# A change to a kernel

A Trainium2 kernel in raw Bass. Each change is traced through the code before it is run; then its result is given, and at the end why.

## The inputs

From the reference program:

~~~python
D_MODEL = 1024
BATCH = 1
SEQ = 256
DEPTH = 2
DEC_BATCH = 8
DEC_SEQ = 1
PAST_LEN = 2048
PAGE_SIZE = 128
N_A_LAYERS = DEPTH // 2
N_B_LAYERS = DEPTH - N_A_LAYERS
N_DENSE = (DEPTH + 1) // 2
N_MOE = DEPTH // 2
POOL_WINDOWS = (2, 4, 8, 16)
N_POOL_GROUPS = len(POOL_WINDOWS)
POOL_GROUP = D_MODEL // N_POOL_GROUPS
POOL_STATE = max(POOL_WINDOWS) - 1
ATTN_GROUPS = ((128, 1), (512, 4), (2048, 16))
N_ATTN_GROUPS = len(ATTN_GROUPS)
N_KV_HEADS = 16
HEAD_DIM = D_MODEL // N_KV_HEADS
N_Q_HEADS = N_ATTN_GROUPS * N_KV_HEADS
MAX_WINDOW = max(w for w, _ in ATTN_GROUPS)
BLK = 128
ROPE_THETA = 10000.0
D_FF = 2816
N_EXPERTS = 8
TOP_K = 2
D_FF_EXPERT = 3584
EPS = 1e-6
kernel_name = "yoco_pool_dilated_attn_step"
_drawn_inputs = setup_inputs
def setup_inputs(seed: int = 0) -> dict:
    key = jax.random.key(seed)
    ks = iter(jax.random.split(key, 48))
    D = D_MODEL
    def nrm(shape, scale=1.0):
        return scale * jax.random.normal(next(ks), shape, jnp.float32)
    def gain(shape):
        return 1.0 + 0.05 * nrm(shape)
    kv_buf = min(MAX_WINDOW, PAST_LEN)
    kv_width = N_KV_HEADS * HEAD_DIM
    return {
        "x_prompt": nrm((BATCH, SEQ, D)),
        "x_sample": nrm((DEC_BATCH, DEC_SEQ, D)),
        "state_pool": nrm((DEC_BATCH, N_A_LAYERS, POOL_STATE, D)),
        "cache_k": nrm((DEC_BATCH, kv_buf, N_KV_HEADS, HEAD_DIM)),
        "cache_v": nrm((DEC_BATCH, kv_buf, N_KV_HEADS, HEAD_DIM)),
        "c_prompt": nrm((BATCH, D)),
        "c_sample": nrm((DEC_BATCH, D)),
        "ada_mix_w": nrm((DEPTH, D, 3 * D), 0.5 * D ** -0.5),
        "ada_mix_b": nrm((DEPTH, 3 * D), 0.02),
        "g_pre_mix": gain((DEPTH, D)),
        "g_post_mix": gain((DEPTH, D)),
        "pool_w": nrm((N_A_LAYERS, N_POOL_GROUPS, POOL_GROUP, POOL_GROUP), POOL_GROUP ** -0.5),
        "pool_scale": 1.0 + 0.1 * nrm((N_A_LAYERS, D)),
        "g_kv": gain((D,)),
        "w_kv": nrm((D, 2 * kv_width), D ** -0.5),
        "w_q": nrm((N_B_LAYERS, D, N_Q_HEADS * HEAD_DIM), D ** -0.5),
        "w_o": nrm((N_B_LAYERS, kv_width, D), kv_width ** -0.5),
        "ada_ffn_w": nrm((DEPTH, D, 3 * D), 0.5 * D ** -0.5),
        "ada_ffn_b": nrm((DEPTH, 3 * D), 0.02),
        "g_pre_ffn": gain((DEPTH, D)),
        "g_post_ffn": gain((DEPTH, D)),
        "ffn_w1": nrm((N_DENSE, D, D_FF), D ** -0.5),
        "ffn_w3": nrm((N_DENSE, D, D_FF), D ** -0.5),
        "ffn_w2": nrm((N_DENSE, D_FF, D), D_FF ** -0.5),
        "router_w": nrm((N_MOE, D, N_EXPERTS), D ** -0.5),
        "router_b": nrm((N_MOE, N_EXPERTS), 0.01),
        "moe_w1": nrm((N_MOE, N_EXPERTS, D, D_FF_EXPERT), D ** -0.5),
        "moe_w3": nrm((N_MOE, N_EXPERTS, D, D_FF_EXPERT), D ** -0.5),
        "moe_w2": nrm((N_MOE, N_EXPERTS, D_FF_EXPERT, D), D_FF_EXPERT ** -0.5),
    }
def setup_inputs(seed=0):
    import zlib
    import numpy as np
    out = dict(_drawn_inputs(seed))
    spreads = {}
    factors = {'router_b': 3.006}
    for name, (base, spread) in spreads.items():
        noise = np.random.default_rng([zlib.crc32(name.encode()), seed]).standard_normal(out[name].shape)
        drawn = base * np.exp(spread * noise) if base else spread * noise
        out[name] = __import__('jax').numpy.asarray(drawn.astype(out[name].dtype))
    for name, factor in factors.items():
        out[name] = (out[name] * factor).astype(out[name].dtype)
    return out
~~~

## The kernel

This version passes the check below. Parts that the changes do not touch are left out, as marked.

~~~python
from contextlib import ExitStack
import concourse.bass as bass
from concourse import mybir
F32 = mybir.dt.float32
F32R = mybir.dt.float32r
I32 = mybir.dt.int32
ALU = mybir.AluOpType
ACT = mybir.ActivationFunctionType
X = mybir.AxisListType.X
P = 128
D = 1024
KC = D // P
T = 256
# ... lines 14 to 19 stand in the diff
H, HD = 16, 64
WIN = (2, 4, 8, 16)
STATE = 15
FF = 2816
FB = FF // P
NE = 8
# ... lines 26 to 37 left out
def _lay():
    at = 0
    for name, n in (("cos", NT), ("sin", NT), ("mask", NG * 256), ("cnt", 4 * 16), ("ident", P), ("rot", P),
                    ("before", P), ("ones", P), ("iota", SLOTS * PASSES), ("tri", NE * NE), ("eps", 1), ("slot", 4), ("head", H)):
# ... lines 42 to 52 left out
def slab_plan():
    plan = []
    ada = [[("ada", s, r, 4, c, 512) for c in range(0, 3 * D, 512) for r in (0, 4)] for s in range(4)]
    plan += ada[0] + ada[1]
    for c in range(0, FF, 256):
        plan += [("w1", 0, 0, KC, c, 256), ("w3", 0, 0, KC, c, 256)]
    for c in range(0, D, 256):
        plan += [("w2", 0, r, min(8, FB - r), c, 256) for r in range(0, FB, 8)]
    plan += ada[2]
    lin = [("wq", 0, 0, KC, c, 256) for c in range(0, NG * D, 256)]
    lin += [("wkv", 0, 0, KC, c, 256) for c in range(0, 2 * D, 256)]
    plan += lin[0:PAIRS]
    for c in range(LIN):
        plan += lin[c + PAIRS:c + PAIRS + 1]
        plan += [("ck", t, 0, 2, 0, D) for t in range(0, NB * NG, 2) if tile_at(t) // 2 == c]
    plan += [("cv", t, 0, 2, 0, D) for t in range(0, NB * NG, 2)]
    plan += [("wo", 0, 0, KC, c, 256) for c in range(0, D, 256)]
    plan += ada[3]
    return plan
def yoco_step(nc, w, o):
    plan = slab_plan()
    first = {}
    for n, item in enumerate(plan):
# ... lines 76 to 78 left out
    split = [n for n, item in enumerate(plan) if item[0] not in ("ck", "cv", "ada")]
    order = {n: i for i, n in enumerate(split)}
    firsts = {}
    for i, n in enumerate(split):
        firsts.setdefault(plan[n][:2], i)
    NSPLIT = len(split)
    ada_order = {n: i for i, n in enumerate(n for n, item in enumerate(plan) if item[0] == "ada")}
# ... lines 86 to 92 left out
    with ExitStack() as ctx:
# ... lines 94 to 104 left out
        def sem(name):
            return ctx.enter_context(nc.semaphore(name))
        wide = [ctx.enter_context(nc.psum_tensor(f"wide{i}", [P, 1024], F32)) for i in range(4)]
        bank = [wide[i // 2][:, 512 * (i % 2):512 * (i % 2 + 1)] for i in range(8)]
# ... lines 109 to 117 left out
        cos, sin, ident, rot, before, ones, iota = (cst(n) for n in ("cos", "sin", "ident", "rot", "before", "ones", "iota"))
        one1 = ones[:, 0:1]
        eps1 = cst("eps")
# ... lines 121 to 123 left out
        xT = sb("xT", [P, KC, NT])
        hT = sb("hT", [P, KC, NT])
        mT = sb("mT", [P, KC, NT])
        tT = sb("tT", [P, KC, NT])
        ada = sb("ada", [P, 4, 24, 1 + NB])
# ... lines 129 to 134 left out
        tHi = over("tHi", "tT", 0, [P, KC, NT], F32R)
        mLo = over("mLo", "mT", 0, [P, KC, NT], F32R)
        hLo = over("hLo", "hT", 0, [P, KC, NT], F32R)
        shared = sb("shared", [P, 4 * NT])
        arow = shared[:, 0:1024].rearrange("p (a n) -> p a n", a=2)
# ... lines 140 to 145 stand in the diff
        flag = sb("flag", [P, 1], I32)
        PHASE = 12840
        phase = sb("phase", [P, PHASE])
        def at(offset, *shape):
            n = 1
# ... lines 151 to 161 left out
        EXT = STATE + T
        xtok = at(0, 3, D)
        crow = at(3072, D)
        strow = at(4096, D)
# ... lines 166 to 174 left out
        pstate = at(0, D)
# ... lines 176 to 179 left out
        BLK = QEND + 2 * D
        kT = at(0, KC, NT)
        qT = at(KC * NT, NG * KC, NT)
        vtok = at(QEND, 2, D)
        ktok = at(QEND, 2, D)
        k_prod = [at(QEND + D * i, D) for i in range(2)]
        q_hi = over("q_hi", "phase", BLK, [P, D], F32R)
        rawT = at(BLK + D, 4, NT)
        rot_a = at(BLK + D + 4 * NT, NT)
        s_soft = at(BLK + D, 387)
        sm = [at(BLK + 1152 * i, NG, 384) for i in range(2)]
        woT = at(0, KC, NT)
        hflat = hT[:, :, :].rearrange("p a b -> p (a b)")
        tflat = tT[:, :, :].rearrange("p a b -> p (a b)")
        mflat = mT[:, :, :].rearrange("p a b -> p (a b)")
        vraw = hT
        q_lo = over("q_lo", "shared", 0, [P, D], F32R)
# ... lines 197 to 201 left out
        k_own = [std[:, 0:P], std[:, P:2 * P], rstd[:, 0:P]]
        s_stat = rstd[:, P:P + 4]
        pnewb = rstd[:, P + 4:2 * P + 4]
        new_rows = mflat[0:64, 0:D]
        sv_own = mflat[:, 1056:1056 + D]
# ... lines 207 to 209 left out
        htok = at(0, 3, D)
        x2tok = at(3072, 3, D)
        gtok = at(6144, 2, D)
        xe_hi = over("xe_hi", "phase", 8192, [P, KC, SLOTS], F32R)
        xe_lo = over("xe_lo", "phase", 9216, [P, KC, SLOTS], F32R)
        xg = hflat[:, 0:D]
        ye = mflat[:, 0:D]
        gsel = mflat[0:1 + NB, D:D + P]
        grow = at(10240, D)[0:1 + NB, :]
        upT_hi = [over(f"upT_hi{i}", "tT", 1024 * i, [P, 4, P], F32R) for i in range(2)]
        upT_lo = [over(f"upT_lo{i}", "tT", 1024 * i + 512, [P, 4, P], F32R) for i in range(2)]
# ... lines 221 to 237 left out
        back = ring[:, 0:3, :].rearrange("p a (b n) -> p (a b) n", n=D)
        fout = ring[:, 3:6, 0:D]
        x_rows = [nc.dram_tensor(f"x_rows{i}", (n, D), F32).ap() for i, n in enumerate(ROWS)]
        y_rows = [nc.dram_tensor(f"y_rows{i}", (n, D), F32).ap() for i, n in enumerate(ROWS)]
# ... lines 242 to 250 left out
            "in_const", "in_vec", "in_x", "in_state", "in_pool", "in_router"))
        act_step, dve_step, pool_step = sem("act_step"), sem("dve_step"), sem("pool_step")
        vec_turned, vec_read = sem("vec_turned"), sem("vec_read")
        c_silu, c_turned, c_read = sem("c_silu"), sem("c_turned"), sem("c_read")
        x_turned, x_taken = sem("x_turned"), sem("x_taken")
# ... lines 256 to 261 stand in the diff
        fup_silu, fup_done = sem("fup_silu"), sem("fup_done")
        fdn_taken = sem("fdn_taken")
        lin_raw, rot_summed, rot_done = sem("lin_raw"), sem("rot_summed"), sem("rot_done")
        kv_turned, kv_taken = sem("kv_turned"), sem("kv_taken")
        pair_ready = sem("pair_ready")
        qr_turned, qr_hi, qr_taken, picked, q_spread, k_used, k_halved, k_summed, s_turned = (sem(n) for n in (
# ... lines 268 to 292 left out
        def slab_source(item):
            name, k, r, nr, c, ncol = item
            a = {"ada": lambda: (w["ada_mix_w"], w["ada_ffn_w"])[k % 2][k // 2], "w1": lambda: w["ffn_w1"][0],
# ... lines 296 to 308 left out
        def expert_source(e, m, j, half):
            if m == 2:
                rows = slice(512 * j + 256 * half, 512 * j + 256 * (half + 1))
# ... lines 312 to 328 left out
        def _(sp):
# ... lines 330 to 335 left out
            for i, name in enumerate(("g_pre_mix", "g_post_mix", "g_pre_ffn", "g_post_ffn")):
# ... lines 337 to 342 left out
            def slab_free(m):
# ... lines 344 to 347 left out
                elif item_is(m, "ada"):
# ... lines 349 to 351 left out
            for n, item in enumerate(plan):
# ... lines 353 to 367 left out
            def experts(e, c, first=False):
                for k, (m, j, half) in enumerate(eslabs):
# ... lines 370 to 385 left out
            for q, n in enumerate((P, P, NB)):
# ... lines 387 to 391 left out
        def _(pe):
# ... lines 393 to 400 left out
            pe.transpose(bank[0][:, 0:96], vrow1[:, :], ident[0:96, 0:96])
            pe.transpose(bank[0][:, 96:176], vrow2[:, :], ident[0:80, 0:80]).then_inc(vec_turned, 1)
            pe.wait_ge(c_silu, 1)
            for k in range(KC):
                mm = pe.transpose(bank[1][:, 9 * k:9 * k + 9], crow[0:9, P * k:P * (k + 1)], ident[0:9, 0:9])
            mm.then_inc(c_turned, 1)
            pe.wait_ge(in_x, 32)
            for k in range(KC):
# ... lines 409 to 411 left out
                for c, n in ((0, P), (1, P), (2, NB)):
                    mm = pe.transpose(b[:, c * P:c * P + n], xtok[0:n, c, P * k:P * (k + 1)], ident[0:n, 0:n])
                mm.then_inc(x_turned, 1)
            pe.wait_ge(in_state, 16)
            for k in range(KC):
                if k >= 2:
                    pe.wait_ge(st_taken, k - 1)
                pe.transpose(bank[4 + k % 2][:, 0:120], strow[0:120, P * k:P * (k + 1)], ident[0:120, 0:120])\
# ... lines 420 to 428 left out
            def ada_product(s, j):
# ... lines 430 to 432 left out
                for half in range(2):
                    n = first[("ada", s)] + 2 * j + half
# ... lines 435 to 437 left out
                                       start=(half == 0), stop=(half == 1))
                    mm.then_inc(ada_used, 1)
                if j >= 1:
                    ada_columns(s, j - 1)
            def norm_sum(i):
# ... lines 443 to 450 stand in the diff
                for i in range(KC):
                    g, m = i // 2, i % 2
                    if i >= 2:
                        pe.wait_ge(pool_taken, i - 1)
                    for k in range(2):
                        mm = pe.matmul(bank[i % 2][:, 0:NT], poolw[:, g, k, P * m:P * (m + 1)], tT[:, 2 * g + k, :],
                                       start=(k == 0), stop=(k == 1))
                    mm.then_inc(pool_summed, 1)
                for k in range(KC):
                    mm = pe.transpose(bank[4 + k // 4][0:STATE + NB, P * (k % 4):P * (k % 4 + 1)], hT[:, k, T - STATE:NT], ident)
                mm.then_inc(ps_turned, 1)
# ... lines 462 to 529 left out
            def query_rows(g):
# ... lines 531 to 533 left out
                for j in range(KC):
                    mm = pe.matmul(bank[6 + j // 4][32 * g:32 * (g + 1), P * (j % 4):P * (j % 4 + 1)], qT[:, g * KC + j, NT - 32:NT], ident,
                                   start=True, stop=True)
                mm.then_inc(qr_turned, 1)
            def spread(t):
                g = t // NB
                rows = slice(32 * g, 32 * (g + 1))
# ... lines 541 to 565 left out
            def sample_weights():
# ... lines 567 to 571 left out
                pe.matmul(bank[5][:, 0:P], pnewb, ident, start=True, stop=True).then_inc(pn_spread, 1)
# ... lines 573 to 733 left out
            for q in range(2):
                cols = slice(512 * q, 512 * (q + 1))
                pe.matmul(bank[4 + q][:, :], gsel[:, :], grow[:, cols], start=True, stop=True)
                mm = pe.matmul(bank[6 + q][0:NB, :], ident[0:1 + NB, 1:1 + NB], grow[:, cols], start=True, stop=True)
# ... lines 738 to 740 left out
            def turn_rows(e, c, ahead):
# ... lines 742 to 744 left out
                for k in range(KC):
                    mm = pe.transpose(bank[k // 4][:, P * (k % 4):P * (k % 4 + 1)], xg[:, P * k:P * (k + 1)], ident)
                    if k % 4 == 3:
                        mm.then_inc(xe_turned, 1)
            def expert(e, c, last):
# ... lines 750 to 762 left out
                def turn(j):
                    pe.wait_ge(up_ready, count(FCH, j + 2))
                    pe.wait_ge(upT_ready, count(FCH, j + 1))
                    for i in range(4):
                        mm = pe.transpose(bank[5][:, SLOTS * i:SLOTS * (i + 1)], up[0:SLOTS, P * i:P * (i + 1)], ident[0:SLOTS, 0:SLOTS])
                    mm.then_inc(up_turned, 1)
                def down(j, between=None):
# ... lines 770 to 773 left out
                    for half in range(2):
                        hi, lo = weights(2, j, half, 2)
                        for i in range(2):
                            for q in range(2):
                                cols = slice(512 * q, 512 * (q + 1))
# ... lines 779 to 807 left out
        def _(act):
            steps = [0]
            def link(ins):
                steps[0] += 1
                ins.then_inc(act_step, 1)
                act.wait_ge(act_step, steps[0])
# ... lines 814 to 830 left out
            act.wait_ge(in_vec, 16 * 10)
            act.activation(crow[0:9, :], crow[0:9, :], ACT.Silu).then_inc(c_silu, 1)
            act.wait_ge(in_const, 32)
            act.activation(ident_r[:, :], ident, ACT.Copy)
            def norm(i, src):
                for hf, ks in enumerate(HALVES):
# ... lines 837 to 843 stand in the diff
                    act.activation(mT[:, i, :], bank[i % 2][:, 0:NT], ACT.Copy, scale=vec2[:, 72 + i:73 + i]).then_inc(pool_taken, 1)
            def pool_state_out():
                act.wait_ge(ps_turned, 1)
                for k in range(2):
                    ins = act.activation(pstate[0:STATE + NB, 512 * k:512 * (k + 1)], bank[4 + k][0:STATE + NB, :], ACT.Copy)
                ins.then_inc(ps_rows, 1)
# ... lines 850 to 852 left out
            for j in range(6):
                ada_rows(0, j)
                if j == 0:
                    norm(0, xT)
            for j in range(6):
                ada_rows(1, j)
                if j == 2:
                    pool_out()
                    norm(1, mT)
                    pool_state_out()
                if j == 4:
                    norm(2, xT)
            highs(firsts[("w1", 0)] + PAIRS)
            act.wait_ge(out_done, 32)
            def operand_high(n, out, src):
                for hf, ks in enumerate(HALVES):
                    act.wait_ge(h_ready, 2 * n - 1 + hf)
                    act.activation(out[:, ks, :], src[:, ks, :], ACT.Copy).then_inc(act_hi, 1)
            operand_high(1, tHi, hT)
# ... lines 872 to 890 left out
            for j in range(6):
                ada_rows(2, j)
                if j == 0:
                    norm(3, mT)
                if j == 2:
                    norm(4, xT)
            i_lin, i_wo = firsts[("wq", 0)], firsts[("wo", 0)]
            highs(i_lin + 1)
            operand_high(2, tHi, hT)
            highs(i_lin + PAIRS)
            def query_high(g):
                rows = slice(32 * g, 32 * (g + 1))
# ... lines 903 to 906 left out
            def pick(t):
                rows = slice(32 * (t // NB), 32 * (t // NB + 1))
# ... lines 909 to 911 left out
                act.activation(q_pick[rows, t % 2, :], ident[rows, col:col + 1].to_broadcast([32, P]), ACT.Copy).then_inc(picked, 1)
# ... lines 913 to 917 left out
            for c in range(LIN):
                act.wait_ge(pair_used, i_lin + c + 1)
                for m in range(2):
                    src = bank[2 * (c % 2) + m][:, 0:NT]
                    r = 2 * c + m
                    if c >= LIN - 4:
                        act.activation(vraw[:, r - 2 * (LIN - 4), :], src, ACT.Copy).then_inc(lin_raw, 1)
# ... lines 925 to 927 left out
                    act.activation(rawT[:, r % 4, :], src, ACT.Copy, scale=(SCALE if c < 4 * NG else 1.0)).then_inc(lin_raw, 1)
                if c == 4 * NG - 1:
                    operand_high(3, tHi, hT)
# ... lines 931 to 937 left out
                if c == LIN - 2:
# ... lines 939 to 941 left out
                    act.activation(s_soft, s_soft, ACT.Exp, bias=s_stat[:, 0:1], accum_out=s_stat[:, 1:2]).then_inc(s_exp, 1)
# ... lines 943 to 962 left out
            def whole_exp(p, n):
# ... lines 964 to 966 left out
                act.activation(sm[n][:, :, 0:T], wide[n][:, 0:768].rearrange("p (g k) -> p g k", g=NG), ACT.Exp,
                               bias=p_stat[:, p % 2, 0, 2 * n:2 * n + 1], accum_out=p_stat[:, p % 2, 1, 2 * n:2 * n + 1]).then_inc(a_exp, 1)
            def early_exp(p, n):
# ... lines 970 to 972 left out
                act.activation(sm[n][:, :, T:T + P], bank[4 + n][:, 0:384].rearrange("p (g k) -> p g k", g=NG), ACT.Exp,
                               bias=p_stat[:, p % 2, 0, 2 * n + 1:2 * n + 2], accum_out=p_stat[:, p % 2, 1, 2 * n + 1:2 * n + 2]).then_inc(a_exp, 1)
# ... lines 975 to 979 left out
            for p in range(KC + 2):
# ... lines 981 to 983 left out
                if p == 1:
                    act.wait_ge(sv_summed, 1)
                    act.wait_ge(n_rows, 32)
                    act.activation(hLo[:, :, T:NT], small[:, :, :], ACT.Copy).then_inc(sv_hi, 1)
# ... lines 988 to 994 left out
                if p >= 2:
                    act.wait_ge(a_out, p - 1)
                    act.activation(hLo[:, p - 2, 0:T], bank[7][:, 0:T], ACT.Copy).then_inc(a_hi, 1)
# ... lines 998 to 1001 left out
            for c in range(4):
                highs(i0 + c + PAIRS)
                act.wait_ge(pair_used, i0 + c + 1)
                for m in range(2):
                    act.activation(woT[:, 2 * c + m, :], bank[((2, 3), (4, 5))[c % 2][m]][:, 0:NT], ACT.Copy).then_inc(wo_taken, 1)
# ... lines 1007 to 1038 left out
            def expert(e, c, last):
# ... lines 1040 to 1044 left out
                for k, (m, j, half) in enumerate(eslabs):
# ... lines 1046 to 1073 left out
            for q, n in enumerate((P, P, NB)):
                act.wait_ge(f_ready, q + 1)
                act.activation(back[0:n, q, :], fout[0:n, q, :], ACT.Square, accum_out=tail_s[0:n, q, 0:1]).then_inc(act_step, 1)
            for q, n in enumerate((P, P, NB)):
                act.wait_ge(act_step, steps[0] + q + 1)
                act.activation(tail_s[0:n, q, 1:2], tail_s[0:n, q, 0:1], ACT.Sqrt, bias=eps1[0:n], scale=1.0 / D).then_inc(f_std, 1)
        @block.vector
        def _(dve):
            steps = [0]
            def link(ins):
                steps[0] += 1
                ins.then_inc(dve_step, 1)
                dve.wait_ge(dve_step, steps[0])
# ... lines 1087 to 1092 left out
            dve.tensor_reduce(fold[:, :], ident.rearrange("p (a b) -> p b a", a=4)[:, 0:9, :], X, ALU.add).then_inc(fold_ready, 1)
            dve.tensor_reduce(cst("head"), ident.rearrange("p (a r) -> p r a", a=8), X, ALU.add)
            for f in range(2):
                dve.tensor_reduce(slot8[:, 4 * f:4 * (f + 1)], ident.rearrange("p (i f r) -> p f i r", f=2, r=16)[:, f], X, ALU.add)
# ... lines 1097 to 1101 left out
            for k in range(KC):
                dve.wait_ge(x_turned, k + 1)
                dve.tensor_copy(xT[:, k, :], bank[2 + k % 2][:, 0:NT]).then_inc(x_taken, 1)
            dve.wait_ge(x_taken, KC)
            dve.sem_inc(norm_in, 2)
# ... lines 1107 to 1111 left out
            def across(a, n):
                return a.unsqueeze(2).to_broadcast(list(a.shape[:2]) + [n])
            def ada_take(s, kind, layer):
                a = ada[:, s]
# ... lines 1116 to 1118 left out
                sums = bank[6][:, 0:216].rearrange("p (m n) -> p m n", m=24)
                link(dve.tensor_tensor(a, sums, across(vec1[:, col:col + 24], 9), ALU.add))
                pre, post = 32 * kind + 8 * layer, 32 * kind + 16 + 8 * layer
                dve.scalar_tensor_tensor(a[:, 8:16, :], a[:, 8:16, :], 1.0, across(vec2[:, pre:pre + 8], 9), ALU.add, ALU.mult)
                link(dve.tensor_tensor(a[:, 16:24, :], a[:, 16:24, :], across(vec2[:, post:post + 8], 9), ALU.mult))
                dve.sem_inc(ada_taken, 1)
# ... lines 1125 to 1134 stand in the diff
                src = tT if src is None else src
                for k in range(ks.start, ks.stop):
                    dve.tensor_scalar(out[:, k, 0:T], src[:, k, 0:T], ada[:, s, 8 + k, 0:1], ada[:, s, k, 0:1], ALU.mult, ALU.add)
                link(dve.tensor_tensor(small[:, ks, :], src[:, ks, T:NT], vec(s, 1, ks)[:, :, 1:9], ALU.mult))
# ... lines 1139 to 1149 stand in the diff
            for ks in HALVES:
                normalise(xT, ks)
            ada_take(0, 0, 0)
            for ks in HALVES:
                modulate(0, hT, ks, None)
            link(dve.tensor_copy(ext[:, :, STATE:EXT], hT[:, :, 0:T]))
            link(dve.tensor_copy(sExt[:, :, :, STATE], hT[:, :, T:NT]))
            link(dve.tensor_tensor(sum_a[:, :, 1:EXT], ext[:, :, 1:EXT], ext[:, :, 0:EXT - 1], ALU.add))
            link(dve.tensor_tensor(sum_b[:, 2:KC, 3:EXT], sum_a[:, 2:KC, 3:EXT], sum_a[:, 2:KC, 1:EXT - 2], ALU.add))
            link(dve.tensor_tensor(sum_a[:, 4:KC, 7:EXT], sum_b[:, 4:KC, 7:EXT], sum_b[:, 4:KC, 3:EXT - 4], ALU.add))
            link(dve.tensor_tensor(sum_b[:, 6:KC, 15:EXT], sum_a[:, 6:KC, 15:EXT], sum_a[:, 6:KC, 7:EXT - 8], ALU.add))
            for g, n in enumerate(WIN):
                s = (sum_a, sum_b)[g % 2]
                ks = slice(2 * g, 2 * g + 2)
                link(dve.scalar_tensor_tensor(tT[:, ks, 16:T], s[:, ks, STATE + 16:EXT], 1.0 / n, ext[:, ks, STATE + 16:EXT],
                                              ALU.mult, ALU.subtract))
                link(dve.tensor_tensor(tT[:, ks, 0:16], s[:, ks, STATE:STATE + 16],
                                       invcnt[:, g, :].unsqueeze(1).to_broadcast([P, 2, 16]), ALU.mult))
                link(dve.tensor_tensor(tT[:, ks, 0:16], tT[:, ks, 0:16], ext[:, ks, STATE:STATE + 16], ALU.subtract))
                for k in range(2 * g, 2 * g + 2):
                    link(dve.tensor_reduce(small[:, k, :], sExt[:, k, :, STATE + 1 - n:STATE + 1], X, ALU.add))
                    link(dve.scalar_tensor_tensor(tT[:, k, T:NT], small[:, k, :], 1.0 / n, sExt[:, k, :, STATE], ALU.mult, ALU.subtract))
            dve.sem_inc(pm_ready, 1)
# ... lines 1173 to 1184 stand in the diff
            for ks in HALVES:
                modulate(1, hT, ks, h_ready)
            lows_to(firsts[("w1", 0)] + PAIRS)
            def operand_low(n, out, src, hi):
                for hf, ks in enumerate(HALVES):
                    dve.wait_ge(act_hi, 2 * n - 1 + hf)
                    dve.tensor_tensor(out[:, ks, :], src[:, ks, :], hi[:, ks, :].bitcast(F32), ALU.subtract).then_inc(act_lo, 1)
            dve.wait_ge(out_done, 32)
            operand_low(1, mLo, hT, tHi)
# ... lines 1194 to 1198 left out
            for c in range(FB // 2):
# ... lines 1200 to 1202 left out
                for m in range(2):
# ... lines 1204 to 1207 left out
                    dve.tensor_tensor(g_new[:, i % 4, :], bank[4 * (c % 2) + 2 + m][:, 0:NT], silu_up[:, i % 2, :], ALU.mult).then_inc(fup_done, 1)
# ... lines 1209 to 1212 left out
            for c in range(4):
                lows_to(min(i0 + 3 * c + 3 + PAIRS, firsts[("wq", 0)]))
                dve.wait_ge(pair_used, i0 + 3 * c + 3)
                for m in range(2):
                    dve.tensor_copy(mT[:, 2 * c + m, :], bank[((0, 1), (4, 5))[c % 2][m]][:, 0:NT]).then_inc(fdn_taken, 1)
# ... lines 1218 to 1227 stand in the diff
                normalise(xT, ks)
            ada_take(2, 0, 1)
            for ks in HALVES:
                modulate(2, hT, ks, h_ready)
            lows_to(i_lin + 1)
            operand_low(2, mLo, hT, tHi)
            def rope(r):
                out = qT[:, r, :] if r < NG * KC else kT[:, r - NG * KC, :]
                dve.wait_ge(rot_summed, r + 1)
                link(dve.tensor_tensor(rot_a, bank[4 + r % 2][:, 0:NT], sin, ALU.mult))
                dve.wait_ge(cos_done, r + 1)
                dve.tensor_tensor(out, out, rot_a, ALU.add).then_inc(rot_done, 1)
                dve.wait_ge(rot_done, r + 1)
            def query_low(g):
                rows = slice(32 * g, 32 * (g + 1))
                dve.wait_ge(qr_hi, g + 1)
                for q in range(2):
                    cols = slice(512 * q, 512 * (q + 1))
                    ins = dve.tensor_tensor(q_lo[rows, cols], bank[6 + q][rows, :], q_hi[rows, cols].bitcast(F32), ALU.subtract)
                ins.then_inc(qr_taken, 1)
            def key_sums(t):
                dve.wait_ge(k_halved, t + 1)
                dve.tensor_reduce(s_scores[:, t // NB, H * (t % NB):H * (t % NB + 1)],
                                  k_prod[t % 2].rearrange("p (h d) -> p h d", d=HD)[:, :, 0:HD // 2], X, ALU.add).then_inc(k_summed, 1)
            def key_products(t):
# ... lines 1253 to 1257 left out
                for q in range(2):
                    cols = slice(512 * q, 512 * (q + 1))
                    ins = dve.tensor_tensor(k_prod[t % 2][:, cols], slab_view(n)[:, t % 2, cols], bank[6 + q], ALU.mult)
                ins.then_inc(k_used, 1)
                if t >= 1:
                    key_sums(t - 1)
# ... lines 1264 to 1270 stand in the diff
                    dve.sem_inc(h_ready, 1)
            def own_keys():
                for a in (std, rstd):
                    ins = dve.memset(a[:, :], 0.0)
                link(ins)
                for g in range(NG):
                    for n in range(2):
                        q = slice(HD * n, HD * (n + 1))
                        ins = dve.tensor_tensor(k_own[g].rearrange("p (b j s) -> p b j s", b=NB, j=KC)[q, :, :, n],
                                                qT[q, g * KC:(g + 1) * KC, T:NT].rearrange("p j b -> p b j"),
                                                kT[q, :, T:NT].rearrange("p j b -> p b j"), ALU.mult)
                link(ins)
                dve.sem_inc(pair_ready, 1)
            def sample_softmax():
# ... lines 1285 to 1289 left out
                link(dve.reciprocal(s_stat[:, 2:3], s_stat[:, 1:2]))
                dve.tensor_scalar(s_soft, s_soft, s_stat[:, 2:3], None, ALU.mult).then_inc(s_prob, 1)
                dve.wait_ge(s_prob, 1)
                link(dve.tensor_reduce(s_stat[:, 3:4], s_soft[:, 384:387], X, ALU.add))
                dve.tensor_copy(pnewb, s_stat[:, 3:4].to_broadcast([P, P])).then_inc(pn_ready, 1)
            for c in range(LIN):
                if c == 1:
                    key_input()
                if c == 4 * NG:
                    operand_low(3, mLo, hT, tHi)
# ... lines 1300 to 1318 left out
            for f in range(2):
                half = slice(4 * f, 4 * (f + 1))
# ... lines 1321 to 1324 left out
            for n in range(2):
                q = slice(HD * n, HD * (n + 1))
                pn = bank[5][q, 0:P].rearrange("p (b j s) -> p j b s", b=NB, j=KC)[:, :, :, n]
                ins = dve.tensor_tensor(small[q, :, :], pn, vraw[q, :, T:NT], ALU.mult)
# ... lines 1329 to 1338 left out
            def weight(p, n):
                dve.wait_ge(a_sum, 2 * p + n + 1)
                link(dve.reciprocal(p_stat[:, p % 2, 2, 2 * n:2 * n + 2], p_stat[:, p % 2, 1, 2 * n:2 * n + 2]))
                dve.tensor_scalar(p_sum[n][:, 0:T], p_sum[n][:, 0:T], p_stat[:, p % 2, 2, 2 * n:2 * n + 1], None, ALU.mult)
                dve.tensor_scalar(p_sum[n][:, T:T + P], p_sum[n][:, T:T + P], p_stat[:, p % 2, 2, 2 * n + 1:2 * n + 2], None, ALU.mult).then_inc(a_norm, 1)
            for p in range(KC + 2):
# ... lines 1345 to 1348 left out
                if p == 1:
                    dve.wait_ge(sv_turned, 1)
                    dve.tensor_tensor(small[:, :, :], small[:, :, :], bank[6][:, 0:NB * KC].rearrange("p (k b) -> p k b", k=KC), ALU.add)\
# ... lines 1352 to 1358 left out
                if p == 0:
                    dve.wait_ge(cache_used, NB * NG // 2)
                    for q in range(2):
                        ins = dve.tensor_tensor(sv_own[:, 512 * q:512 * (q + 1)].rearrange("p (h d) -> p h d", d=HD),
                                                bank[6 + q].rearrange("p (h d) -> p h d", d=HD),
                                                cst("head")[:, 8 * q:8 * (q + 1)].unsqueeze(2).to_broadcast([P, 8, HD]), ALU.mult)
                    ins.then_inc(sv_picked, 1)
                if p == 1:
                    dve.wait_ge(sv_hi, 1)
                    dve.tensor_tensor(mLo[:, :, T:NT], small[:, :, :], hLo[:, :, T:NT].bitcast(F32), ALU.subtract).then_inc(sv_done, 1)
                if 1 <= p <= KC:
                    weight(p - 1, 1)
                if p >= 2:
                    dve.wait_ge(a_hi, p - 1)
                    dve.tensor_tensor(mLo[:, p - 2, 0:T], bank[7][:, 0:T], hLo[:, p - 2, 0:T].bitcast(F32), ALU.subtract).then_inc(a_taken, 1)
                if 5 <= p < KC:
                    lows_to(i_wo + p - 4)
            lows_to(NSPLIT)
# ... lines 1377 to 1386 stand in the diff
            ada_take(3, 1, 1)
            for ks in HALVES:
                modulate(3, hT, ks, h_ready)
            dve.memset(lg, 0.0)
            dve.memset(r_c, 0.0)
            dve.tensor_copy(gsel[:, :], ident[0:1 + NB, 0:1].to_broadcast([1 + NB, P]))
            link(dve.tensor_scalar(rowbase, iota[:, 0:NE], float(SLOTS), None, ALU.mult))
# ... lines 1394 to 1399 left out
            mine, other = lg.unsqueeze(3).to_broadcast(cube), lg.unsqueeze(2).to_broadcast(cube)
            dve.tensor_tensor(r_a, other, mine, ALU.is_gt)
            link(dve.tensor_tensor(r_b, other, mine, ALU.is_equal))
            link(dve.tensor_tensor(r_b, r_b, tri.unsqueeze(1).to_broadcast(cube), ALU.mult))
            link(dve.tensor_tensor(r_a, r_a, r_b, ALU.add))
            link(dve.tensor_reduce(rank, r_a, X, ALU.add))
# ... lines 1406 to 1411 left out
            dve.tensor_tensor(r_a[:, 0:2, 0, :], bank[1][:, 0:2 * NE].rearrange("p (q e) -> p q e", q=2), rowbase.unsqueeze(1).to_broadcast([P, 2, NE]), ALU.add)
            link(dve.tensor_tensor(r_a[0:NB, 2, 0, :], bank[1][0:NB, 2 * NE:3 * NE], rowbase[0:NB, :], ALU.add))
            dve.tensor_copy(r_a[:, 0:2, 1, :], bank[1][:, 0:2 * NE].rearrange("p (q e) -> p q e", q=2))
            link(dve.tensor_copy(r_a[0:NB, 2, 1, :], bank[1][0:NB, 2 * NE:3 * NE]))
            for c in range(1, PASSES):
                ins = dve.tensor_scalar(r_a[:, :, 1 + c, :], r_a[:, :, 1, :], SLOTS * c - 0.5, float((NE - 1) * SLOTS), ALU.is_gt, ALU.mult)
            link(ins)
            for c in range(1, PASSES):
                link(dve.tensor_tensor(r_a[:, :, 0, :], r_a[:, :, 0, :], r_a[:, :, 1 + c, :], ALU.add))
            for i in range(2):
                ins = dve.tensor_tensor(r_b[:, :, i, :], r_a[:, :, 0, :], picks[:, i], ALU.mult)
            link(ins)
            for i in range(2):
                ins = dve.tensor_reduce(rowsum[:, i, :], r_b[:, :, i, :], X, ALU.add)
            link(ins)
            dve.tensor_copy(row[:, 0], rowsum).then_inc(row_ready, 1)
            link(dve.tensor_scalar(r_d, rowsum, ROWS[0] - 0.5, 4.0 * (ROWS[0] + ROWS[1]), ALU.is_lt, ALU.mult))
            link(dve.tensor_tensor(r_d, r_d, rowsum, ALU.add))
            dve.tensor_scalar(row[:, 1], r_d, -float(ROWS[0]), None, ALU.add).then_inc(row_ready, 1)
            dve.wait_ge(lg_exp, 1)
            link(dve.tensor_tensor(r_c, r_c, sel, ALU.mult))
            link(dve.tensor_reduce(r_s[:, :, 1:2], r_c, X, ALU.add))
            link(dve.reciprocal(r_s[:, :, 2:3], r_s[:, :, 1:2]))
            link(dve.tensor_tensor(gate, r_c, r_s[:, :, 2:3].to_broadcast([P, 3, NE]), ALU.mult))
            for i in range(2):
                ins = dve.tensor_tensor(r_b[:, :, i, :], gate, picks[:, i], ALU.mult)
            link(ins)
            for i in range(2):
                ins = dve.tensor_reduce(gpair[:, i, :], r_b[:, :, i, :], X, ALU.add)
# ... lines 1441 to 1449 left out
            for q in range(2):
                cols = slice(512 * q, 512 * (q + 1))
# ... lines 1452 to 1468 left out
            def expert(e, c, last):
# ... lines 1470 to 1475 left out
                for k, (m, j, half) in enumerate(eslabs):
                    if (m, half) == (3, 1):
                        dve.wait_ge(pair_used, used_by(e, c, 3, j))
                        dve.wait_ge(silu_done, count(FCH, j + 2))
                        dve.tensor_tensor(up[0:SLOTS, :], bank[4][0:SLOTS, :], up_s[0:SLOTS, :], ALU.mult).then_inc(up_ready, 1)
# ... lines 1481 to 1509 left out
            for q, n in tiles:
# ... lines 1511 to 1513 left out
                dve.tensor_tensor(fout[0:n, q, :], fout[0:n, q, :], x2tok[0:n, q, :], ALU.add).then_inc(y_done, 1)
        @block.gpsimd
        def _(pool):
            pool.dma_start(o["pool_sample"][:, 0, 0:STATE - 1, :], w["state_pool"][:, 0, 1:STATE, :]).then_inc(moved_up, 16)
            pool.wait_ge(moved_up, 16)
            def turned_half(r):
                out = qT[:, r, :] if r < NG * KC else kT[:, r - NG * KC, :]
                pool.wait_ge(lin_raw, r + 1)
                pool.tensor_tensor(out, rawT[:, r % 4, :], cos, ALU.mult).then_inc(cos_done, 1)
            def halve(t):
                pool.wait_ge(k_used, t + 1)
                x = k_prod[t % 2].rearrange("p (h d) -> p h d", d=HD)
                pool.tensor_tensor(x[:, :, 0:HD // 2], x[:, :, 0:HD // 2], x[:, :, HD // 2:HD], ALU.add).then_inc(k_halved, 1)
# ... lines 1527 to 1532 left out
            for p in range(KC):
                for n in range(2):
# ... lines 1535 to 1537 left out
                    pool.tensor_tensor(p_sum[n], sm[n][:, 0, :], sm[n][:, 1, :], ALU.add).then_inc(pool_step, 1)
                    pool.wait_ge(pool_step, 2 * p + n + 1)
                    pool.tensor_tensor(p_sum[n], p_sum[n], sm[n][:, 2, :], ALU.add).then_inc(a_sum, 1)
# ... lines 1541 to 1555 left out
            def collect(over, done):
                for q, n in enumerate(rows):
                    for i in range(2):
                        pool.indirect_dma_start(back[0:n, 3 * i + q, :], None, y_rows[over][:, :],
                                                bass.IndirectOffsetOnAxis(ap=row[0:n, over, i, q:q + 1], axis=0),
                                                bounds_check=ROWS[over] - 1, oob_is_err=False).then_inc(done[q], 16)
# ... lines 1562 to 1570 left out
            def experts(c):
                for e in range(NE):
                    done = c * NE + e
                    if e == 0:
                        if c:
                            pool.wait_ge(xe_turned, 2 * done)
                        rows_in(0, c)
                    if e + 1 < NE:
                        pool.wait_ge(xe_turned, 2 * (done + 1))
                        rows_in(e + 1, c)
                    pool.wait_ge(y0_copied, done + 2)
                    pool.wait_ge(y1_copied, done + 2)
                    pool.dma_start(slab_rows(y_rows, e, c), ye[:, :]).then_inc(y_stored, 16)
                    pool.wait_ge(y_stored, 16 * (done + 1))
# ... lines 1585 to 1653 left out
~~~

## The check

Each version is built for the chip and then run in the instruction-level simulator with its race detector on. The run must end, and the outputs must be finite and agree with the reference within bounds. A version can fail by a data race, a semaphore race, a deadlock, NaN or inf, wrong values, a read of memory that it has not written, or a refusal by the build. The simulator fills memory that was never written with NaN and refuses most reads of bytes that still belong to an earlier tile.

## Change 1, to the kernel above

~~~diff
--- before.py
+++ after.py
@@ -14,6 +14,7 @@
 NB = 8
 HALVES = (slice(0, KC // 2), slice(KC // 2, KC))
 NT = T + NB
+NQ = NT // 4
 PAST = 2048
 GROUPS = ((128, 1), (512, 4), (2048, 16))
 NG = len(GROUPS)
@@ -140,6 +141,8 @@
         g_new = shared[:, :].rearrange("p (a n) -> p a n", a=4)
         std = sb("std", [P, NT])
         rstd = sb("rstd", [P, NT])
+        std4, inv4 = std[:, 0:NQ], std[:, NQ:2 * NQ]
+        spread_rstd = bank[7][:, P:P + NT]
         small = sb("small", [P, KC, NB])
         rw = sb("rw", [P, KC, NE])
         rb = sb("rb", [1, NE])
@@ -256,6 +259,7 @@
         st_turned, st_taken = sem("st_turned"), sem("st_taken")
         ada_taken = sem("ada_taken")
         norm_in, sq_ready, norm_summed, std_ready = sem("norm_in"), sem("sq_ready"), sem("norm_summed"), sem("std_ready")
+        norm_root, norm_spread = sem("norm_root"), sem("norm_spread")
         h_ready = sem("h_ready")
         pm_ready, pool_summed, pool_taken = sem("pm_ready"), sem("pool_summed"), sem("pool_taken")
         ps_turned = sem("ps_turned")
@@ -443,8 +447,15 @@
                 for k in range(KC):
                     if k % (KC // 2) == 0:
                         pe.wait_ge(sq_ready, 2 * i + 2 * k // KC + 1)
-                    mm = pe.matmul(bank[7][:, 0:NT], ones, tT[:, k, :], start=(k == 0), stop=(k == KC - 1))
+                    for j in range(4):
+                        mm = pe.matmul(bank[7][32 * j:32 * (j + 1), 0:NQ], ones[:, 0:32], tT[:, k, NQ * j:NQ * (j + 1)],
+                                       start=(k == 0), stop=(k == KC - 1))
                 mm.then_inc(norm_summed, 1)
+                pe.wait_ge(std_ready, i + 1)
+                for j in range(4):
+                    mm = pe.matmul(bank[7][:, P + NQ * j:P + NQ * (j + 1)], ident[:, 32 * j:32 * j + 1].to_broadcast([P, P]), inv4,
+                                   start=True, stop=True)
+                mm.then_inc(norm_spread, 1)
             def pool_mixer():
                 pe.wait_ge(in_pool, 16)
                 pe.wait_ge(pm_ready, 1)
@@ -837,7 +848,7 @@
                     act.wait_ge(norm_in, 2 * i + hf + 1)
                     act.activation(tT[:, ks, :], src[:, ks, :], ACT.Square).then_inc(sq_ready, 1)
                 act.wait_ge(norm_summed, i + 1)
-                act.activation(std[:, :], bank[7][:, 0:NT], ACT.Sqrt, bias=eps1, scale=1.0 / D).then_inc(std_ready, 1)
+                act.activation(std4, bank[7][:, 0:NQ], ACT.Sqrt, bias=eps1, scale=1.0 / D).then_inc(norm_root, 1)
             def pool_out():
                 for i in range(KC):
                     act.wait_ge(pool_summed, i + 1)
@@ -1125,10 +1136,11 @@
             def wide4(a, n=KC // 2):
                 return a.unsqueeze(1).to_broadcast([P, n, a.shape[-1]])
             def inverse(i):
-                dve.wait_ge(std_ready, i + 1)
-                link(dve.reciprocal(rstd[:, :], std[:, :]))
+                dve.wait_ge(norm_root, i + 1)
+                dve.reciprocal(inv4, std4).then_inc(std_ready, 1)
+                dve.wait_ge(norm_spread, i + 1)
             def normalise(src, ks):
-                link(dve.tensor_tensor(tT[:, ks, :], src[:, ks, :], wide4(rstd[:, :]), ALU.mult))
+                link(dve.tensor_tensor(tT[:, ks, :], src[:, ks, :], wide4(spread_rstd[:, :]), ALU.mult))
             def vec(s, first, ks):
                 return ada[:, s, 8 * first + ks.start:8 * first + ks.stop]
             def modulate(s, out, ks, done, src=None):
@@ -1139,11 +1151,13 @@
                 link(dve.tensor_tensor(out[:, ks, T:NT], small[:, ks, :], vec(s, 0, ks)[:, :, 1:9], ALU.add))
                 if done is not None:
                     dve.sem_inc(done, 1)
-            def residual(s, ks, done):
-                for k in range(ks.start, ks.stop):
-                    dve.scalar_tensor_tensor(xT[:, k, 0:T], tT[:, k, 0:T], ada[:, s, 16 + k, 0:1], xT[:, k, 0:T], ALU.mult, ALU.add)
-                link(dve.tensor_tensor(small[:, ks, :], tT[:, ks, T:NT], vec(s, 2, ks)[:, :, 1:9], ALU.mult))
-                link(dve.tensor_tensor(xT[:, ks, T:NT], xT[:, ks, T:NT], small[:, ks, :], ALU.add))
+            def gated(s, src):
+                for k in range(KC):
+                    dve.tensor_scalar(hT[:, k, 0:T], src[:, k, 0:T], ada[:, s, 16 + k, 0:1], None, ALU.mult)
+                link(dve.tensor_tensor(hT[:, :, T:NT], src[:, :, T:NT], vec(s, 2, slice(0, KC))[:, :, 1:9], ALU.mult))
+            def residual(ks, done):
+                normalise(hT, ks)
+                link(dve.tensor_tensor(xT[:, ks, :], xT[:, ks, :], tT[:, ks, :], ALU.add))
                 if done is not None:
                     dve.sem_inc(done, 1)
             inverse(0)
@@ -1173,12 +1187,12 @@
             for hf in range(2):
                 dve.wait_ge(pool_taken, KC // 2 * (hf + 1))
                 dve.sem_inc(norm_in, 1)
+            dve.wait_ge(ps_turned, 1)
+            gated(0, mT)
             inverse(1)
             for ks in HALVES:
-                normalise(mT, ks)
-                residual(0, ks, norm_in)
+                residual(ks, norm_in)
             inverse(2)
-            dve.wait_ge(ps_turned, 1)
             for ks in HALVES:
                 normalise(xT, ks)
             ada_take(1, 1, 0)
@@ -1218,10 +1232,10 @@
             for hf in range(2):
                 dve.wait_ge(fdn_taken, KC // 2 * (hf + 1))
                 dve.sem_inc(norm_in, 1)
+            gated(1, mT)
             inverse(3)
-            for hf, ks in enumerate(HALVES):
-                normalise(mT, ks)
-                residual(1, ks, norm_in)
+            for ks in HALVES:
+                residual(ks, norm_in)
             i_lin, i_wo = firsts[("wq", 0)], firsts[("wo", 0)]
             inverse(4)
             for ks in HALVES:
@@ -1264,7 +1278,7 @@
             def key_input():
                 dve.wait_ge(act_lo, 4)
                 for ks in HALVES:
-                    link(dve.tensor_tensor(hT[:, ks, :], xT[:, ks, :], wide4(rstd[:, :]), ALU.mult))
+                    link(dve.tensor_tensor(hT[:, ks, :], xT[:, ks, :], wide4(spread_rstd[:, :]), ALU.mult))
                     for k in range(ks.start, ks.stop):
                         ins = dve.tensor_scalar(hT[:, k, :], hT[:, k, :], vec2[:, 64 + k:65 + k], None, ALU.mult)
                     link(ins)
@@ -1377,10 +1391,10 @@
             for hf in range(2):
                 dve.wait_ge(wo_taken, KC // 2 * (hf + 1))
                 dve.sem_inc(norm_in, 1)
+            gated(2, woT)
             inverse(5)
-            for hf, ks in enumerate(HALVES):
-                normalise(woT, ks)
-                residual(2, ks, norm_in)
+            for ks in HALVES:
+                residual(ks, norm_in)
             inverse(6)
             for ks in HALVES:
                 normalise(xT, ks)
~~~

### Trace

1. The hunks, in order.
- `NQ = NT // 4`: NT = 256 + 8 = 264, so NQ = 66.
- `std4, inv4` are `std[:, 0:66]` and `std[:, 66:132]`; `spread_rstd` is `bank[7][:, 128:392]`, in PSUM.
- New semaphores `norm_root`, `norm_spread`.
- `norm_sum` on TensorE: four column-tile accumulations into `bank[7][32j:32j+32, 0:66]`, then a wait on `std_ready` and four matmuls into `bank[7][:, 128+66j:128+66(j+1)]`, ending in `norm_spread`.
- ScalarE `norm`: Sqrt of `bank[7][:, 0:66]` into `std4`, now incrementing `norm_root`.
- `inverse`: reciprocal into `inv4`, increments `std_ready`, waits `norm_spread`; `normalise` reads `spread_rstd`.
- `residual` is split into `gated` (writes `hT`) and a new `residual` (reads `hT`, writes `tT`, `xT`).
- `dve.wait_ge(ps_turned, 1)` moves up before `gated(0, mT)`.
- `gated(1, mT)` before `inverse(3)`.
- `key_input` reads `spread_rstd` in place of `rstd`.
- `gated(2, woT)` before `inverse(5)`.

2. Do the four accumulation groups in bank 7 disturb each other? Group j writes partitions 32j to 32j+31 with `start=(k == 0)`. The Trainium skill, "PSUM — Partial Sum Buffer", states that a first matmul clears bits over the bank only on the quadrants it writes, so groups in different quadrants are independent. `ones[:, 0:32]` gives M = 32 and the output starts at 0, 32, 64, 96, which are the column tile positions. Partition 32j holds the sums of tokens 66j to 66j+65; j = 3 ends at token 263.

3. The spread. The stationary operand `ident[:, 32j:32j+1].to_broadcast([P, P])` has row 32j all ones and the other rows zero, so the output on every partition is `inv4[32j, :]`. Columns: j = 0 gives 128:194, j = 3 gives 326:392, inside the 512 of the bank and clear of 0:66. Each matmul has `start=True, stop=True`; the clearing touches bits only, and the earlier columns keep their data. All 128 partitions of `inv4` are written by the reciprocal, so no zero multiplies unwritten memory. On a stationary operand with step 0, the Trainium skill does not say; this stays a risk of refusal.

4. The semaphore chain for norm i. `sq_ready` reaches 2i+2, TensorE sums, `norm_summed` = i+1, ScalarE Sqrt gives `norm_root` = i+1, the reciprocal gives `std_ready` = i+1, TensorE spreads, `norm_spread` = i+1. Each has one incrementing engine. The spread writes bank 7 only after the ScalarE read, through `norm_root` and `std_ready`. For a cycle: TensorE now blocks on VectorE reaching `inverse(i)`. For i = 0, `inverse(0)` is reached after `x_taken`. For i = 1, `ps_turned` comes from `pool_mixer`; ScalarE places `pool_out()` before `norm(1, mT)`, and the wait for `ps_turned` is met only if TensorE issues those transposes before `norm_sum(1)`. They sit inside `pool_mixer`, whose outputs the squares of norm 1 need, so they come first in program order. No cycle appears in the printed lines.

5. Does the next `norm_sum` write bank 7 while VectorE still reads the spread? In `residual`, each half does `normalise` from `spread_rstd`, adds into `xT`, and increments `norm_in`. Take norm 1 into norm 2. The counter `norm_in` is 2 after the load and 4 after the `pool_taken` loop. `residual(HALVES[0], norm_in)` brings it to 5. ScalarE `norm(2, xT)` waits `norm_in >= 2*2 + 0 + 1 = 5`, squares `xT[:, 0:4]` into `tT[:, 0:4]`, and brings `sq_ready` to 5.

6. TensorE `norm_sum(2)` at k = 0 waits `sq_ready >= 2*2 + 0 + 1 = 5` and then writes `bank[7][0:32, 0:66]` and the three other quadrants for k = 0 to 3. Meanwhile VectorE runs `residual(HALVES[1], norm_in)`, whose first instruction reads `bank[7][:, 128:392]` on all 128 partitions. Only the wait at k = 4, `sq_ready >= 6`, follows that read. The bytes are disjoint, but the bank and quadrants are the same. The PSUM page warns that two engines on one bank and quadrant collide whether or not the columns differ. The TensorE lines between `norm_sum(1)` and `norm_sum(2)` are left out; ScalarE puts two `ada_rows` between the norms, and no printed line ties those to VectorE's second half. In the old code VectorE read `rstd` in SBUF, so no wait had to cover this. The same pattern recurs for 3 into 4 (`norm_in` 9) and 5 into 6 (`norm_in` 13). The printed lines leave a bank conflict unordered.

7. `key_input` now depends on bank 7 surviving from `inverse(4)` until `c == 1` of the LIN loop, behind only `act_lo >= 4`. Among the other users of bank 7, `query_rows` writes `bank[6 + j // 4]`, and `key_products` reads `bank[6 + q]` after `spread`. `query_rows(0)` needs the eight roped `qT` blocks of group 0, from slabs c = 0 to 3, and `rope` runs on VectorE later in program order than `key_input` at c = 1, signalled by `rot_done`. The wait lines of `query_rows` are left out, but its data dependence puts it after `key_input`. This place looks ordered.

8. The writes of `gated` into `hT`. For s = 0, the TensorE transposes of `hT[:, k, T-STATE:NT]` are covered by the moved `ps_turned` wait. For s = 1, `operand_high(1, tHi, hT)` on ScalarE is covered by `act_hi`, waited in `operand_low(1)`; the subtract itself reads `hT` on VectorE long before, with VectorE's waits on `fdn_taken`, raised by its own later copies, between. For s = 2, `hLo` overlays `hT` and feeds the `wo` matmuls; `gated(2)` follows `wo_taken >= 8`, each of which follows `pair_used`, so those reads have ended. The eight `tensor_scalar` writes are followed by one linked write, and `residual` reads after `inverse`.

9. `normalise(hT, ks)` writes `tT` after `norm_spread`, which follows `norm_summed`, so TensorE has finished reading the squares. The instruction has one PSUM input, which is legal. The arithmetic (src · gate) · rstd equals the old (src · rstd) · gate up to rounding.

10. `std` is reused by `own_keys` and `k_own`: the memset of `std` comes after the spread of norm 4 has read `inv4` (`norm_spread` = 5 waited on VectorE). `rstd` is still memset before its use as `k_own[2]`. Norm 5 rewrites `std4` after attention, as the old Sqrt did.

11. Weighing. Values, shapes and semaphore counts hold. The fault found is step 6: TensorE's first-half sums of the next norm write bank 7 while VectorE's second `normalise` reads the same bank and quadrants, with no wait between them in the printed code. It is first met between norms 1 and 2 and repeats twice more. A refusal of the step-0 stationary operand would come earlier but has no stated rule behind it. A pass would need the omitted TensorE lines to order all three places, or a detector that judges by bytes. The forecast is a data race by PSUM bank conflict.

Verdict before the run: it fails with a data race (chance of passing: 25 in 100).

### Result

The version failed with a data race.

~~~text
PsumBankConflict: PSUM bank conflict (core 0): PE WRITE(wide3) and the earlier DVE READ(wide3) both use PSUM bank 7, partitions 0-31, and nothing orders them: the earlier instruction is DVE instruction #90 and engine PE is only synchronized with DVE instructions through #89.
Prior Instruction I-12237 : DVE TensorTensor out=[dt.float32@tT_56_set+1056:[[2112, 128], [1, 1056]]] in=[dt.float32@hT_54_set+1056:[[2112, 128], [1, 1056]], dt.float32@wide3_set+640:[[1024, 128], [0, 4], [1, 264]]] op=AluOpType.mult  update:S[dve_step]++1
Current Instruction I-1679 :  PE Matmult wait:S[sq_ready]>=5 out=[dt.float32@wide3_set+512:[[1024, 32], [1, 66]]] in=[dt.float32@tT_56_set:[[2112, 128], [1, 66]], dt.float32@const_52_set+1744:[[1965, 128], [1, 32]]] start_tensor_calc=True stop_tensor_calc=False tile_size=(128, 32) tile_position=(0, 0) 
~~~

## Trying a fix

Step 6 found it. DVE #90 is the second half's `normalise`, reading `spread_rstd` (`wide3` from column 640) into `tT` at 1056; the PE matmul waits only `sq_ready` >= 5, and PE knows DVE through #89. Both PSUM reads must precede the first `norm_in` of `residual`, in all three calls.

~~~diff
--- before.py
+++ after.py
@@ -1157,5 +1157,7 @@
                 link(dve.tensor_tensor(hT[:, :, T:NT], src[:, :, T:NT], vec(s, 2, slice(0, KC))[:, :, 1:9], ALU.mult))
             def residual(ks, done):
-                normalise(hT, ks)
+                if ks is HALVES[0]:
+                    for half in HALVES:
+                        normalise(hT, half)
                 link(dve.tensor_tensor(xT[:, ks, :], xT[:, ks, :], tT[:, ks, :], ALU.add))
                 if done is not None:
~~~

Both linked reads of bank 7 now end before `norm_in` reaches 5, 9 or 13, so the `sq_ready` wait at k = 0 covers them. ScalarE then squares into the half of `tT` whose add has ended, and the other half keeps its products. No semaphore count and no buffer changes. The remaining risk is a left-out TensorE write to bank 7 during the reads of norms 2, 4 or 6, or before `key_input`. A pass is the likelier end. Chance of passing: 77 in 100.

The patched version passed the check.

The pass confirms that the patched order at norms 2, 4 and 6 and the later PSUM read in `key_input` satisfy the check; the patched version was not run on a chip. The patch cures the fault and keeps the change whole. It gives up the overlap of first-half squares and sums with the second `normalise`. "Must precede" is too strong: having `norm_sum` wait for `sq_ready` 2i + 2 before k = 0 would do.

## Why change 1 failed

The deciding rule is in the Trainium skill, "PSUM — Partial Sum Buffer": two engines that access one bank and quadrant at the same time collide even on disjoint columns. The half-wise handshake stood in the original kernel, where it was safe because `normalise` read `rstd` in SBUF.

On a chip an overlap raises `PSUM_COLLISION` and can corrupt the read, by that page (not run).

The trace in hindsight. Steps 5 and 6 decided it, and both hold. Step 6 rested on left-out TensorE lines; the message settles that they hold no ordering wait for the reported pair. Its repeats at `norm_in` 9 and 13 recount correctly, but no run tested them alone. Step 3's doubt about the step-0 stationary operand is settled for the build and simulator only, since the patched version keeps it. Step 4 assumed the left-out call order of `pool_mixer` and `norm_sum(1)`; the run got past it. Step 7 inferred left-out waits, and step 8 a left-out increment of `pair_used`. The patched version keeps the PSUM read in `key_input` and the writes of `gated` into `hT`, so its pass bears both steps out under the check.

To carry over. When a change moves an operand from SBUF into PSUM, list every access to it and check that each access by another engine to the same bank and quadrant, read or write, is ordered before or after it, whatever the columns. A producer that signals per half can release the next stage while its second half still reads.
